# A change to a kernel

A Trainium2 kernel in raw Bass. Each change is traced through the code before it is run; then its result is given, and at the end why.

## The inputs

From the reference program:

~~~python
D_MODEL = 1024
BATCH = 1
SEQ = 128
DEPTH = 2
DEC_BATCH = 1
DEC_SEQ = 512
PAST_LEN = 128
GRID_W = 64
H_A = 4
DQK_A = 64
DV_A = 128
QK_W_A = H_A * 2 * DQK_A
W_A = H_A * DV_A
G_B = 4
DG_B = 64
W_B = G_B * DG_B
CHUNK_B = 128
H_C = 4
DK_C = 64
DV_C = 64
WK_C = H_C * DK_C
W_C = H_C * DV_C
CHUNK_C = 64
MIX_W = W_A + W_B + W_C
OFF_QA = 0
OFF_KA = OFF_QA + QK_W_A
OFF_VA = OFF_KA + QK_W_A
OFF_UB = OFF_VA + W_A
OFF_VB = OFF_UB + W_B
OFF_IC = OFF_VB + W_B
OFF_FC = OFF_IC + W_C
OFF_QC = OFF_FC + 2 * WK_C
OFF_GC = OFF_QC + 2 * WK_C
N_IN = OFF_GC + W_C
Q_BLOCK = 128
ROPE_THETA = 10000.0
N_EXP = 16
N_GROUP = 4
EXP_PER_GROUP = N_EXP // N_GROUP
TOP_K = 2
GROUP_TOP = 2
D_FF_E = 512
MOE_BLOCK = 128
LN_EPS = 1e-5
ALPHA = (2 * DEPTH) ** 0.25
BETA = (8 * DEPTH) ** -0.25
kernel_name = 'hybrid_diffusion_step'
_drawn_inputs = setup_inputs
def setup_inputs(seed: int = 0) -> dict:
    key = jax.random.key(seed)
    ks = jax.random.split(key, 26)
    f32 = jnp.float32
    nrm = lambda k, s: jax.random.normal(k, s, f32)
    return {
        'x_prompt': nrm(ks[0], (BATCH, SEQ, D_MODEL)),
        'x_sample': nrm(ks[1], (DEC_BATCH, DEC_SEQ, D_MODEL)),
        'c': nrm(ks[2], (DEC_BATCH, D_MODEL)),
        'cache_k': nrm(ks[3], (DEC_BATCH, DEPTH, PAST_LEN, H_A, 2, DQK_A)),
        'cache_v': nrm(ks[4], (DEC_BATCH, DEPTH, PAST_LEN, H_A, DV_A)),
        'state_hgrn': 0.5 * nrm(ks[5], (DEC_BATCH, DEPTH, 2, H_C, DK_C, DV_C)),
        'c_ctx': nrm(ks[6], (D_MODEL,)),
        'w_ada': 0.5 * D_MODEL ** -0.5 * nrm(ks[7], (DEPTH, D_MODEL, 6 * D_MODEL)),
        'b_ada': 0.02 * nrm(ks[8], (DEPTH, 6 * D_MODEL)),
        'w_in': D_MODEL ** -0.5 * nrm(ks[9], (DEPTH, D_MODEL, N_IN)),
        'w_out': BETA * MIX_W ** -0.5 * nrm(ks[10], (DEPTH, MIX_W, D_MODEL)),
        'diff_lambda': 0.1 * nrm(ks[11], (DEPTH, 4, DQK_A)),
        'attn_norm_g': 1.0 + 0.02 * nrm(ks[12], (DEPTH, DV_A)),
        'mlp_ln_g': 1.0 + 0.02 * nrm(ks[13], (DEPTH, W_B)),
        'mlp_ln_b': 0.02 * nrm(ks[14], (DEPTH, W_B)),
        'w_spatial': CHUNK_B ** -0.5 * nrm(ks[15], (DEPTH, G_B, CHUNK_B, CHUNK_B)),
        'b_spatial': 1.0 + 0.02 * nrm(ks[16], (DEPTH, G_B, CHUNK_B)),
        'hgrn_lb': nrm(ks[17], (2, DEPTH, WK_C)),
        'hgrn_norm_g': 1.0 + 0.02 * nrm(ks[18], (DEPTH, W_C)),
        'ln_g': 1.0 + 0.02 * nrm(ks[19], (DEPTH, 2, D_MODEL)),
        'ln_b': 0.02 * nrm(ks[20], (DEPTH, 2, D_MODEL)),
        'w_router': D_MODEL ** -0.5 * nrm(ks[21], (D_MODEL, N_EXP)),
        'router_bias': 0.01 * nrm(ks[22], (N_EXP,)),
        'w_gate': D_MODEL ** -0.5 * nrm(ks[23], (DEPTH, N_EXP, D_MODEL, D_FF_E)),
        'w_up': D_MODEL ** -0.5 * nrm(ks[24], (DEPTH, N_EXP, D_MODEL, D_FF_E)),
        'w_down': BETA * D_FF_E ** -0.5 * nrm(ks[25], (DEPTH, N_EXP, D_FF_E, D_MODEL)),
    }
def setup_inputs(seed=0):
    import zlib
    import numpy as np
    out = dict(_drawn_inputs(seed))
    spreads = {}
    factors = {'cache_k': 3.676,
     'cache_v': 3.416,
     'state_hgrn': 8.0,
     'diff_lambda': 5.68,
     'attn_norm_g': 30.709,
     'mlp_ln_g': 37.9,
     'mlp_ln_b': 39.354,
     'b_spatial': 37.042,
     'hgrn_norm_g': 40.309}
    for name, (base, spread) in spreads.items():
        noise = np.random.default_rng([zlib.crc32(name.encode()), seed]).standard_normal(out[name].shape)
        drawn = base * np.exp(spread * noise) if base else spread * noise
        out[name] = __import__('jax').numpy.asarray(drawn.astype(out[name].dtype))
    for name, factor in factors.items():
        out[name] = (out[name] * factor).astype(out[name].dtype)
    return out
~~~

## The kernel

This version passes the check below. Parts that the changes do not touch are left out, as marked.

~~~python
import math
from contextlib import ExitStack
import concourse.bass as bass
from concourse import mybir
from concourse.alu_op_type import AluOpType as ALU
ACT = mybir.ActivationFunctionType
AXX = mybir.AxisListType.X
F32 = mybir.dt.float32
I32 = mybir.dt.int32
U8 = mybir.dt.uint8
P = 128
D = 1024
DEPTH = 2
NT = 5
T = NT * P
KD = D // P
NIN = 3584
HA = 4
DQ = 64
SCALE = DQ ** -0.5
HC = 4
JOBS = [0, 2, 1, 3]
UNITS = [
    [(10, 0, 0), (11, 1, 1), (12, 2, 2), (13, 3, 3), (14, 4, 4), (15, 5, 6), (16, 7, 8)],
    *[[(n, 0, 0), (n + 1, 1, 1), (n + 2, 2, 2), (n + 3, 3, 4), (n + 4, 5, 6), (n + 5, 7, 8)] for n in (17, 23, 29)]]
LEVELS = [64, 32, 16, 8, 4, 2, 1]
NL = len(LEVELS)
GB = 4
NE = 16
DFF = 512
OVB = 9
NB = NE + OVB
NEG = 1e30
ALPHA = (2 * DEPTH) ** 0.25
EPS = 1e-5
W = 512
SLOT = KD * W
COLS = {"F": 2304, "Q": 2816, "I": 2048, "G": 3328, "UV": 1536, "VA": 1024, "KA": 512, "QA": 0}
N_PJ, N_PJA, N_PJV = 45, 35, 10
N_TR, N_VAR = 6 * NT, 2 + 3 * NT
SLABS = [3, 2]
C_ID, C_TRI, C_W4, C_W16, C_E128, C_IOTA, C_TOK, C_COS, C_SIN, C_SCAN, C_END = (
    0, 128, 384, 388, 404, 420, 548, 553, 809, 1065, 1710)
def nth(l, per, n):
    return l * per + n
def loadsA(l, j, uses):
    return l * (192 if j == 2 else 176) + (16 + 16 * uses + (16 if j == 2 else 0))
def lam_init(l):
    return 0.8 - 0.6 * math.exp(-0.3 * l)
def build_program(nc, A):
    with ExitStack() as ctx:
        def sb(name, shape, dt=F32):
            return ctx.enter_context(nc.sbuf_tensor("sb_" + name, shape, dt))
        def sem(name):
            return ctx.enter_context(nc.semaphore(name))
        def dram(name, shape):
            return nc.dram_tensor(name, shape, F32, kind="Internal").ap()
# ... lines 58 to 74 left out
        psum = ctx.enter_context(nc.psum_tensor("psum", [P, 4096], F32))
        ident = cst[:, C_ID:C_ID + P]
        def nat(u):
            return x[:, u % 5, (u // 5) * 512:(u // 5) * 512 + 512]
        ar = arena
        def view(off, n, pattern=None, **kw):
            v = ar[:, off:off + n]
            return v.rearrange(pattern, **kw) if pattern else v
        HG = 5120
# ... lines 84 to 86 left out
        BW = NT * (P + 1)
# ... lines 88 to 95 left out
        AT = view(HG + 12825, 2560, "p (r h t) -> p r h t", r=2, h=2)
        AT2 = view(HG + 12825, 2560)
        S = view(HG + 15385, 1792, "p (r s e) -> p r s e", r=2, s=7)
# ... lines 99 to 131 left out
        mrow2 = [view(SLOT, W), view(SLOT + W, W), view(HG + 5632, W)]
# ... lines 133 to 135 left out
        def slotA(j):
            return wA[:, j * SLOT:(j + 1) * SLOT]
        def slotB(j):
            return ar[:, wB + j * SLOT:wB + (j + 1) * SLOT]
        def bank(i, n=512):
            return psum[:, i * 512:i * 512 + n]
# ... lines 142 to 145 left out
        def sm(n):
            o[0] += n
            return small[:, o[0] - n:o[0]]
# ... lines 149 to 157 left out
        nmx, negm = sm(2), sm(40)
# ... lines 159 to 173 left out
        R = [view(25884 + 80 * i, 80, "p (t e) -> p t e", t=NT) for i in range(12)]
        chosen = view(25884, 80)
        before = view(27300, 96)
# ... lines 177 to 186 left out
        lb_exp = sem("lb_exp")
        lbs_ready = sem("lbs_ready")
        landedA = [sem(f"landedA{j}") for j in range(3)]
        landedB = [sem(f"landedB{j}") for j in range(3)]
        landed_m, landed_h = sem("landed_m"), [sem("landed_h0"), sem("landed_h1")]
        row_mm, row_sum, bias2_in, m25_out = sem("row_mm"), sem("row_sum"), sem("bias2_in"), sem("m25_out")
        x_ready, x_spilled, x_back = sem("x_ready"), sem("x_spilled"), sem("x_back")
        m01_in, m2_in, prm_in, ln1_in = sem("m01_in"), sem("m2_in"), sem("prm_in"), sem("ln1_in")
        m34_in, m5_in, ln2_in, kv_in = sem("m34_in"), sem("m5_in"), sem("ln2_in"), sem("kv_in")
        h_ready, tr_done, tr_evac = sem("h_ready"), sem("tr_done"), sem("tr_evac")
        pj_done, pjA, pjV = sem("pj_done"), sem("pjA_evac"), sem("pjV_evac")
        f_ready, g_ready, k_ready = sem("f_ready"), sem("g_ready"), sem("k_ready")
        D_ready, E_ready, Q_ready, K_ready = sem("D_ready"), sem("E_ready"), sem("Q_ready"), sem("K_ready")
# ... lines 200 to 205 left out
        r_ready, r_tr, r_evac = sem("r_ready"), sem("r_tr"), sem("r_evac")
        sc_done, nm_ready, p_ready, pd_ready = sem("sc_done"), sem("nm_ready"), sem("p_ready"), sem("pd_ready")
# ... lines 208 to 226 left out
            ("sp", nc.sync), ("pe", nc.tensor), ("act", nc.scalar), ("gp", nc.gpsimd), ("dve", nc.vector))}
        PRE = 2
        def until(eng, signal, n):
            eng.wait_ge(signal, n)
            eng.sem_inc(passed[eng.engine], 1)
        def in_block(l, c0, w=W):
            return bass.AP(A["w_in"].tensor, l * (D * NIN) + c0, [[NIN, P], [P * NIN, KD], [1, w]])
        def out_block(l, c0):
            return bass.AP(A["w_out"].tensor, l * (D * D) + c0, [[D, P], [P * D, KD], [1, W]])
        def gate_up(name, l, e):
            return bass.AP(A[name].tensor, (l * NE + e) * (D * DFF), [[DFF, P], [P * DFF, KD], [1, DFF]])
        def down(l, e):
            return bass.AP(A["w_down"].tensor, (l * NE + e) * (D * DFF), [[D, P], [P * D, 4], [1, D]])
        def rows(name, off, n):
            return bass.AP(A[name].tensor, off, [[0, P], [1, n]])
        def mod_rows(l, m, n):
            return bass.AP(mod_dram.tensor, l * (12 * D) + m * D, [[0, P], [6 * D, 2], [1, n * D]])
        def s3(v, k=KD):
            return v.rearrange("p (k c) -> p k c", k=k)
        def ada_piece(slab, q):
            l, c0 = slab * 4 * W // (6 * D), slab * 4 * W % (6 * D)
            return bass.AP(A["w_ada"].tensor, l * (6 * D * D) + 2 * q * (P * 6 * D) + c0,
                           [[6 * D, P], [P * 6 * D, 2], [1, 4 * W]])
        def ada_bias(slab, g):
            return bass.AP(A["b_ada"].tensor, slab * 4 * W + g * W, [[0, 32], [1, W]])
        def mod_out_rows(slab, g):
            l, c0 = slab * 4 * W // (6 * D), slab * 4 * W % (6 * D)
            return bass.AP(mod_dram.tensor, l * (12 * D) + c0 + g * W, [[6 * D, 2], [1, W]])
        slots4, landed4 = [slotA(0), slotA(1), slotA(2), slotM], landedA + [landed_m]
        pieces = [slotA(0), slotM]
        block = ctx.enter_context(nc.Block())
        @block.sync
        def _(sp):
# ... lines 260 to 264 left out
            for l in range(DEPTH):
                order = ["F", "Q", "I", "UV", "VA", "KA", "QA"]
                for b, nm in enumerate(order):
# ... lines 268 to 273 left out
                    if nm == "I":
                        sp.dma_start(dst[:, :, 0:256], in_block(l, COLS["I"], 256)).then_inc(landedA[2], 16)
                        sp.dma_start(dst[:, :, 256:512], in_block(l, COLS["G"], 256)).then_inc(landedA[2], 16)
                    else:
                        sp.dma_start(dst, in_block(l, COLS[nm])).then_inc(landedA[b % 3], 16)
                    if b == 0:
                        if l == 0:
                            sp.wait_ge(mod_out, 64)
                        else:
                            sp.wait_ge(m25_out, 64 * SLABS[0])
                        sp.sem_inc(passed[sp.engine], 1)
                        sp.wait_ge(lbs_ready, 1)
                        sp.sem_inc(passed[sp.engine], 1)
                        sp.dma_start(ishift.rearrange("p y m d -> p y (m d)"), mod_rows(l, 0, 2)).then_inc(m01_in, 16)
                for half in range(2):
                    b = 7 + half
                    until(sp, pj_done, nth(l, N_PJ, 5 * (b - 2)))
                    sp.dma_start(s3(slotA(b % 3)), out_block(l, half * W)).then_inc(landedA[b % 3], 16)
                until(sp, pj_done, nth(l, N_PJ, 35))
                for i in range(4 * SLABS[l]):
                    if i >= 2:
                        until(sp, row_mm, nth(l, 12, i - 1))
                    sp.dma_start(s3(pieces[i % 2], 2), ada_piece(3 * l + 1 + i // 4, i % 4)).then_inc(landed_h[i % 2], 16)
                until(sp, pj_done, nth(l, N_PJ, N_PJ))
                with sp.Fori(0, NE // 2) as i:
                    for p in range(2):
                        slot, landed = ((slotA, landedA), (slotB, landedB))[p]
                        until(sp, gate_done, nth(l, NE, i * 2 + p + PRE - 1))
                        sp.dma_start(s3(slot(0)), gate_up("w_gate", l, i * 2 + p)).then_inc(landed[0], 16)
                        until(sp, up_done, nth(l, NE, i * 2 + p + PRE - 1))
                        sp.dma_start(s3(slot(1)), gate_up("w_up", l, i * 2 + p)).then_inc(landed[1], 16)
                        until(sp, y_done, nth(l, 2 * NE, i * 4 + 2 * p + 2))
                        sp.dma_start(s3(slot(2), 4), down(l, i * 2 + p)).then_inc(landed[2], 16)
                until(sp, pos_ready, l + 1)
                nov = sp.value_load(novi[0:1, :], min_val=0, max_val=OVB)
# ... lines 309 to 329 left out
            until(sp, out_y, 16 * NT)
            until(sp, out_k, 16 * DEPTH)
            until(sp, out_v, 16 * DEPTH)
            until(sp, out_s, 128 * DEPTH)
        @block.tensor
        def _(pe):
            def ada_products(slot, q, b):
                w = s3(slot, 2)
                for kk in range(2):
                    k = 2 * q + kk
                    for g in range(4):
                        mm = pe.matmul(bank(b)[32 * g:32 * g + 32, :], condW[:, k, :], w[:, kk, g * W:(g + 1) * W],
                                       start=k == 0, stop=k == KD - 1)
                return mm
            pe.wait_ge(cond_ready, 1)
            for q in range(4):
                pe.wait_ge(landed4[q], 16)
                ada_products(slots4[q], q, 0).then_inc(ada_mm, 1)
            pe.wait_ge(consts, 16 * 5)
            pe.sem_inc(gate_done, PRE)
# ... lines 350 to 353 left out
            for l in range(DEPTH):
                def tile_transposes(n, chunks):
                    for half in range(2):
                        if n > 0:
                            pe.wait_ge(tr_evac, nth(l, N_TR, 2 * n - 1 + half))
                        for q in range(4):
                            mm = pe.transpose(bank(6 + half)[:, q * P:(q + 1) * P], chunks[4 * half + q], ident)
                        mm.then_inc(tr_done, 1)
# ... lines 362 to 365 left out
                def bank_free(n):
                    if 3 <= n < N_PJA + 3:
                        pe.wait_ge(pjA, nth(l, N_PJA, n - 2))
                    elif n >= N_PJA + 3:
                        pe.wait_ge(pjV, nth(l, N_PJV, n - 2 - N_PJA))
                def landed(b):
                    pe.wait_ge(landedA[b % 3], loadsA(l, b % 3, b // 3 + 1))
                def features_unit(b, c):
                    w, n = s3(slotA(b % 3)), 5 * b + c
                    bank_free(n)
                    for cc_ in ([c] if c < 4 else range(4)):
                        out, tok = ((bank(n % 3), slice(P, T)) if c < 4
                                    else (bank(n % 3)[:, cc_ * P:(cc_ + 1) * P], slice(0, P)))
                        for k in range(KD):
                            mm = pe.matmul(out, w[:, k, cc_ * P:(cc_ + 1) * P], hT[:, k, tok],
                                           start=k == 0, stop=k == KD - 1)
                    mm.then_inc(pj_done, 1)
                def unit_part(n, ks):
                    b, t = n // 5, n % 5
                    w = s3(slotA(b % 3))
                    for k in ks:
                        mm = pe.matmul(bank(n % 3), hT[:, k, t * P:(t + 1) * P], w[:, k, :],
                                       start=k == 0, stop=k == KD - 1)
                    return mm
# ... lines 390 to 393 left out
                def U(h):
                    return psum[:, (3 + 2 * h) * 512:(3 + 2 * h) * 512 + T]
                for ci, c in enumerate(JOBS):
                    def projections(place):
                        for n, first, second in UNITS[ci]:
                            if first == place:
                                if n % 5 == 0:
                                    landed(n // 5)
                                bank_free(n)
                                unit_part(n, range(0, 4))
                            if second == place:
                                unit_part(n, range(4, KD)).then_inc(pj_done, 1)
# ... lines 406 to 463 left out
                for u in range(10):
# ... lines 465 to 468 left out
                    if u >= 2:
                        pe.wait_ge(r_evac, nth(l, 10, u - 1))
                    for q in range(4):
                        mm = pe.transpose(bank(7 if u % 2 else 6)[:, q * P:(q + 1) * P], nat(u)[:, q * P:(q + 1) * P], ident)
# ... lines 473 to 480 left out
                def region(n):
                    return psum[:, (n % 2) * 1536:(n % 2) * 1536 + 1280]
                def keys(t):
                    return (640, 768, [5]) if t == 0 else (0, 640, list(range(5)))
                def scores(n):
                    t, h = n // 4, n % 4
                    k0, k1, _ = keys(t)
                    if n >= 2:
                        pe.wait_ge(at_evac, nth(l, 20, n - 1))
                    parts = ([(0, 0, P), (1, 0, P)] if t == 0 else
                             [(0, 512, 640), (0, 0, 512), (1, 384, 640), (1, 0, 384)])
                    for i, (m, a, b) in enumerate(parts):
                        r = slice(64 * m, 64 * m + 64)
                        if i == len(parts) - 1:
                            pe.wait_ge(sc_first, nth(l, 20, n + 1))
                        mm = pe.matmul(region(n)[:, m * 640 + a:m * 640 + b], qT[r, h, t * P:(t + 1) * P],
                                       kT[r, h, k0 + a:k0 + b], start=True, stop=True)
                        if i == 0:
                            mm.then_inc(sc_first, 1)
                    mm.then_inc(sc_done, 1)
                def probs_v(n):
                    t, h = n // 4, n % 4
                    pe.wait_ge(at_evac, nth(l, 20, n + 1))
                    if h == 0 and t:
                        pe.wait_ge(oa_evac, nth(l, NT, t))
                    vs = keys(t)[2]
                    for i, s_ in enumerate(vs):
                        mm = pe.matmul(bank(6)[:, h * P:(h + 1) * P], pdT[:, n % 2, i * P:(i + 1) * P],
                                       vv[s_][:, h * P:(h + 1) * P], start=i == 0, stop=i == len(vs) - 1)
                    mm.then_inc(pv_done, 1)
                pe.wait_ge(r_evac, nth(l, 10, 10))
                pe.wait_ge(kv_in, nth(l, 32, 32))
                pe.wait_ge(pjA, nth(l, N_PJA, N_PJA))
                pe.wait_ge(sp_used, l + 1)
                def row_products(n):
                    if n >= 4 * SLABS[l]:
                        return
                    pe.wait_ge(landed_h[n % 2], l * 96 + 16 * (n // 2 + 1))
                    if n % 4 == 0 and n:
                        pe.wait_ge(row_sum, nth(l, 3, n // 4))
                    ada_products(pieces[n % 2], n % 4, 7).then_inc(row_mm, 1)
                scores(0)
                for n in range(20):
                    if n + 1 < 20:
                        scores(n + 1)
                    if n:
                        probs_v(n - 1)
                    row_products(n)
                    pe.wait_ge(pd_ready, nth(l, 20, n + 1))
                    for i in range(len(keys(n // 4)[2])):
                        mm = pe.transpose(region(n)[:, i * P:(i + 1) * P], pd[:, n % 2, i * P:(i + 1) * P], ident)
                    mm.then_inc(at_tr, 1)
                probs_v(19)
                pe.wait_ge(mix_ready, l + 1)
                for t in range(NT):
                    tile_transposes(NT + t, [oa[:, t, k * P:(k + 1) * P] for k in range(4)]
                                    + [uv[:, t, k * P:(k + 1) * P] for k in range(2)]
                                    + [oc[:, t, k * P:(k + 1) * P] for k in range(2)])
                landed(7)
                landed(8)
                def router(t):
                    pe.wait_ge(h_ready, nth(l, 2 * NT, NT + t + 1))
                    tile_transposes(2 * NT + t, [hh[:, t % 2, k * P:(k + 1) * P] for k in range(KD)])
                    pe.wait_ge(tr_evac, nth(l, N_TR, 4 * NT + 2 * t + 2))
                    for k in range(KD):
                        mm = pe.matmul(bank(3)[:, t * NE:(t + 1) * NE], hTt[:, k, :], rw[:, k, :],
                                       start=k == 0, stop=k == KD - 1)
                    mm.then_inc(rt_mm, 1)
# ... lines 549 to 564 left out
                pe.matmul(bank(4)[:, 0:96], cst[:, C_TRI + P:C_TRI + 2 * P], before, start=True, stop=False)
                pe.matmul(bank(4)[:, 0:80], cst[:, C_TRI:C_TRI + P], chosen, start=False, stop=True).then_inc(rank_mm, 1)
                pe.wait_ge(at_ready, l + 1)
                for a in range(2 * NT):
# ... lines 569 to 572 left out
                    def tokens_in(p):
                        pe.wait_ge(xg_in[p], l * 128 + i * 16 + 16)
                        if p:
                            pe.wait_ge(xT_dve, nth(l, NE // 2, i + 1))
                        for half in range(2):
                            for q in range(4):
                                k = 4 * half + q
                                mm = pe.transpose(bank(6 + half)[:, q * P:(q + 1) * P], xg[p][:, k * P:(k + 1) * P], ident)
                            mm.then_inc(xT_done, 1)
                    def weights(p, j):
                        base = loadsA(l, j, 3) if p == 0 else l * 128
                        pe.wait_ge((landedA, landedB)[p][j], base + i * 16 + 16)
                        return (slotA, slotB)[p](j)
                    def hidden(p, j, done):
                        w = s3(weights(p, j))
                        for k in range(KD):
                            mm = pe.matmul(bank(2 * p + j), xgT[p][:, k, :], w[:, k, :], start=k == 0, stop=k == KD - 1)
                        mm.then_inc(done, 1)
                    def turn_hidden(p):
                        pe.wait_ge(a_ready, nth(l, NE, i * 2 + p + 1))
                        for q in range(4):
                            mm = pe.transpose(bank(6 + p)[:, q * P:(q + 1) * P], av[p][:, q * P:(q + 1) * P], ident)
                        mm.then_inc(aT_done, 1)
                    def outputs(p, half):
                        w = s3(weights(p, 2), 4)
                        for k in range(4):
                            mm = pe.matmul(bank(4 + half), aT[p][:, k, :], w[:, k, half * W:(half + 1) * W],
                                           start=k == 0, stop=k == 3)
                        mm.then_inc(y_done, 1)
# ... lines 602 to 664 left out
        def _(act):
# ... lines 666 to 680 left out
            act.activation(lbx, lbx, ACT.Exp)
            act.activation(lams, lams, ACT.Exp).then_inc(lb_exp, 1)
            for l in range(DEPTH):
                act.dma_start(ag, rows("attn_norm_g", l * 128, 128)).then_inc(prm_in, 16)
# ... lines 685 to 691 left out
                act.dma_start(x_dram.rearrange("(t p) d -> p t d", p=P), x[:]).then_inc(x_spilled, 16)
                def tile_evac(n, dst):
                    for half in range(2):
                        act.wait_ge(tr_done, nth(l, N_TR, 2 * n + half + 1))
                        act.activation(dst[:, 4 * half:4 * half + 4, :],
                                       bank(6 + half).rearrange("p (k t) -> p k t", k=4), ACT.Copy).then_inc(tr_evac, 1)
                for t in range(NT):
                    tile_evac(t, hT[:, :, t * P:(t + 1) * P])
                def unit_ready(n):
                    act.wait_ge(pj_done, nth(l, N_PJ, n + 1))
                    return bank(n % 3)
# ... lines 703 to 728 left out
                for ci, c in enumerate(JOBS):
# ... lines 730 to 738 left out
                    for j in range(NL):
                        act.wait_ge(D_ready, nth(l, 32, 8 * ci + j + 1))
                        act.activation(Eb[:, j % 2], Eb[:, j % 2], ACT.Exp).then_inc(E_ready, 1)
                        if j and j - 1 in at:
                            projected(at[j - 1])
                    act.wait_ge(Q_ready, nth(l, 32, 8 * ci + 6))
                    act.wait_ge(K_ready, nth(l, 32, 8 * ci + 6))
                    beta = bsum[:, ci % 2, :, 1:P + 1] if c < 2 else bsum[:, ci % 2, :, 0:P]
                    act.activation(Eb[:, 1].rearrange("p (w t) -> p w t", w=NT), beta, ACT.Exp).then_inc(E_ready, 1)
                    projected(at[6])
                    act.wait_ge(D_ready, nth(l, 32, 8 * ci + 8))
                    act.activation(Eb[:, 0], Eb[:, 0], ACT.Exp).then_inc(E_ready, 1)
                    act.activation(eB[:, c, :], bsum[:, ci % 2, :, P], ACT.Exp).then_inc(E_ready, 1)
                    act.wait_ge(ke_t, nth(l, 4, ci + 1))
                    act.activation(KEn.rearrange("p w d -> p (w d)"), psum[:, 1536:1536 + T], ACT.Copy).then_inc(ke_evac, 1)
                    projected(at[8])
                    if c >= 2:
                        act.wait_ge(s_ready, nth(l, 4, ci + 1))
                        for h in range(2):
                            for dr in range(2):
                                dst = bass.AP(A["new_s"].tensor, l * 32768 + (dr * 16384 + (c - 2 + c - 2 + h) * 4096), [[64, 64], [1, 64]])
                                act.dma_start(dst, S[64 * h:64 * h + 64, dr, (1, 0)[dr], 64 * h:64 * h + 64]).then_inc(out_s, 16)
                act.wait_ge(o_mm, nth(l, 4, 4))
                act.dma_start(kT[:, :, 0:P], bass.AP(A["kcT"].tensor, l * 65536, [[512, P], [P, 4], [1, P]])).then_inc(kv_in, 16)
                for u in range(10):
                    act.wait_ge(r_tr, nth(l, 10, u + 1))
                    t = u % 5
                    if u < 5:
                        k0 = 640 if t == 0 else t * P
                        dst = kT[:, :, k0:k0 + P]
                    else:
                        dst = qT[:, :, t * P:(t + 1) * P]
                    act.activation(dst, bank(7 if u % 2 else 6).rearrange("p (h t) -> p h t", h=HA), ACT.Copy).then_inc(r_evac, 1)
                for s_ in range(SLABS[l]):
                    for g in range(4):
                        act.dma_start(mrow2[s_][32 * g:32 * g + 32, :], ada_bias(3 * l + 1 + s_, g)).then_inc(bias2_in, 16)
                act.wait_ge(out_k, l * 16 + 16)
                act.dma_start(x[:], x_dram.rearrange("(t p) d -> p t d", p=P)).then_inc(x_back, 16)
                def exps(n):
                    nk = P if n < 4 else T
                    act.wait_ge(nm_ready, nth(l, 20, n + 1))
                    for m in range(2):
                        a = act.activation(Pb[:, n % 2, m, 0:nk], psum[:, (n % 2) * 1536 + m * 640:(n % 2) * 1536 + m * 640 + nk],
                                           ACT.Exp, bias=negm[:, 2 * n + m:2 * n + m + 1], scale=SCALE,
                                           accum_out=Z[:, 2 * n + m:2 * n + m + 1])
                    a.then_inc(p_ready, 1)
                exps(0)
                for n in range(20):
                    nk = P if n < 4 else T
                    if n + 1 < 20:
                        exps(n + 1)
                    act.wait_ge(at_tr, nth(l, 20, n + 1))
                    if n >= 2:
                        act.wait_ge(pv_done, nth(l, 20, n - 1))
                    act.activation(pdT[:, n % 2, 0:nk], psum[:, (n % 2) * 1536:(n % 2) * 1536 + nk], ACT.Copy).then_inc(at_evac, 1)
                    if n in (6, 10, 14) and n // 4 <= SLABS[l]:
                        s_ = n // 4 - 1
                        act.wait_ge(row_sum, nth(l, 3, s_ + 1))
                        for g in range(4):
                            act.dma_start(mod_out_rows(3 * l + 1 + s_, g), mrow2[s_][32 * g:32 * g + 2, :]).then_inc(m25_out, 16)
                act.wait_ge(m25_out, l * 192 + 64 * SLABS[l])
                act.wait_ge(pv_done, nth(l, 20, 20))
                act.wait_ge(out_v, l * 16 + 16)
                act.dma_start(gate_mod[:], mod_rows(l, 2, 1)).then_inc(m2_in, 16)
                act.wait_ge(mix_ready, l + 1)
                act.dma_start(lnb[:, 0, :], rows("ln_g", l * 2048, D)).then_inc(ln1_in, 16)
                act.dma_start(lnb[:, 1, :], rows("ln_b", l * 2048, D)).then_inc(ln1_in, 16)
# ... lines 806 to 820 left out
                with act.Fori(0, NE // 2) as i:
                    for p in range(2):
                        if p:
                            act.wait_ge(xT_done, nth(l, 2 * NE, i * 4 + 4 + 2 * PRE))
                            act.activation(xgT[1], psum[:, 3072:4096].rearrange("p (k t) -> p k t", k=KD), ACT.Copy).then_inc(xT_act, 1)
                        act.wait_ge(gate_done, nth(l, NE, i * 2 + p + 1 + PRE))
                        act.activation(sg[p], bank(2 * p), ACT.Silu).then_inc(sg_ready, 1)
                    for p in range(2):
                        act.wait_ge(aT_done, nth(l, NE, i * 2 + p + 1))
                        act.activation(aT[p], bank(6 + p).rearrange("p (k t) -> p k t", k=4), ACT.Copy).then_inc(aT_ready, 1)
                    act.wait_ge(yA_evac, nth(l, NE, i * 2 + 2))
                    act.dma_start(bass.AP(exp_dram.tensor, i * (2 * P * D), [[D, P], [1, D]]), yb[0]).then_inc(y_stored[0], 16)
                    for half in range(2):
                        act.wait_ge(y_done, nth(l, 2 * NE, i * 4 + 3 + half + 2 * PRE))
                        if half == 0:
                            act.wait_ge(y_stored[1], l * 128 + i * 16 + 16)
                        act.activation(yb[1][:, half * W:(half + 1) * W], bank(4 + half), ACT.Copy).then_inc(yB_evac, 1)
                    act.wait_ge(yB_evac, nth(l, NE, i * 2 + 2 + 2))
                    act.dma_start(bass.AP(exp_dram.tensor, i * (2 * P * D) + P * D, [[D, P], [1, D]]), yb[1]).then_inc(y_stored[1], 16)
# ... lines 840 to 842 left out
                with act.Fori(0, OVB) as j:
                    with act.If(nov > j):
                        act.wait_ge(ov_pe, l * (6 * OVB) + j * 6 + 7)
                        act.activation(xgT[0], psum[:, 3072:4096].rearrange("p (k t) -> p k t", k=KD), ACT.Copy).then_inc(ov_act, 1)
                        act.wait_ge(ov_pe, l * (6 * OVB) + j * 6 + 8)
                        act.activation(sg[0], bank(0), ACT.Silu).then_inc(ov_act, 1)
                        act.wait_ge(ov_pe, l * (6 * OVB) + j * 6 + 10)
                        act.activation(aT[0], bank(6).rearrange("p (k t) -> p k t", k=4), ACT.Copy).then_inc(ov_act, 1)
                        act.wait_ge(ov_pe, l * (6 * OVB) + j * 6 + 12)
                        until(act, ov_st, l * (16 * OVB) + j * 16 + 16)
                        act.activation(yb[0], psum[:, 2048:3072], ACT.Copy).then_inc(ov_act, 1)
                        act.wait_ge(ov_act, l * (4 * OVB) + j * 4 + 4)
                        act.dma_start(bass.AP(exp_dram.tensor, j * (P * D) + NE * P * D, [[D, P], [1, D]]), yb[0]).then_inc(ov_st, 16)
# ... lines 856 to 864 left out
                for t in range(NT):
                    act.wait_ge(rstd_ready, nth(l, N_VAR, 3 + 2 * NT + t))
                    act.activation(x[:, t, :], x[:, t, :], ACT.Identity, bias=nmr[:, t:t + 1],
                                   scale=rstd[:, t:t + 1]).then_inc(centred, 1)
        @block.gpsimd
        def _(gp):
# ... lines 871 to 878 left out
            for l in range(DEPTH):
                until(gp, x_ready, nth(l, NT, NT))
                def inv_sqrt(n, dst, src):
                    until(gp, var_ready, nth(l, N_VAR, n))
                    gp.tensor_tensor(dst, src, mhalf[:, 0:dst.shape[1]], ALU.pow).then_inc(rstd_ready, 1)
                def add_shift(t):
                    until(gp, scaled, nth(l, NT, t + 1))
                    gp.tensor_tensor(x[:, t, :], x[:, t, :], lnb[:, 1, :], ALU.add).then_inc(x_ready, 1)
# ... lines 887 to 975 left out
        def _(v):
            dr_ = v.drain
            def tt(out, a, b, op=ALU.mult):
                return v.tensor_tensor(out, a, b, op)
            def ts(out, a, s1, s2=None, op0=ALU.mult, op1=ALU.add):
                return v.tensor_scalar(out, a, s1, None, op0) if s2 is None else v.tensor_scalar(out, a, s1, s2, op0, op1)
            def stt(out, a, s, b, op0, op1):
                return v.scalar_tensor_tensor(out, a, s, b, op0, op1)
# ... lines 984 to 1025 left out
            for l in range(DEPTH):
                def modulated(dst, t, m):
                    y = 0 if t == 0 else 1
                    stt(dst, m[:, y, 1, :], 1.0, x[:, t, :], ALU.add, ALU.mult)
                    dr_()
                    return tt(dst, dst, m[:, y, 0, :], ALU.add)
# ... lines 1032 to 1050 left out
                def w5(ap):
                    return ap.rearrange("p (w t) -> p w t", w=NT)
                def distance(ci, c, j, dst):
                    m = LEVELS[j]
                    nb = P // (2 * m)
                    b0 = 1 if c < 2 else 0
                    beta = bsum[:, ci % 2, :, b0:b0 + P].rearrange("p w (b u m) -> p w b u m", b=nb, u=2)
                    out = dst.rearrange("p (w b u m) -> p w b u m", w=NT, b=nb, u=2)
                    mid = bsum[:, ci % 2, :, 1:P + 1].rearrange("p w (b u m) -> p w b u m", b=nb, u=2)[:, :, :, 0, m - 1:m]
                    midb = mid.to_broadcast([P, NT, nb, m])
                    tt(out[:, :, :, 1, :], beta[:, :, :, 1, :], midb, ALU.subtract)
                    return tt(out[:, :, :, 0, :], midb, beta[:, :, :, 0, :], ALU.subtract)
# ... lines 1063 to 1085 left out
                for ci, c in enumerate(JOBS):
# ... lines 1087 to 1097 left out
                    dr_()
                    ts(gpad[:, :, 1:P + 1], w5(kf[:, c]), omlb[:, c:c + 1], lb[:, c:c + 1]).then_inc(f_ready, 1)
                    dr_()
                    ts(kf[:, c], kf[:, c], nomlb[:, c:c + 1], omlb[:, c:c + 1]).then_inc(k_ready, 1)
                    v.wait_ge(g_ready, nth(l, 4, ci + 1))
                    v.tensor_tensor_scan(bsum2[:, ci % 2], cst[:, C_SCAN:C_SCAN + BW], gpad2, 0.0, ALU.mult, ALU.add)
# ... lines 1104 to 1110 left out
                    def take(j):
                        mk = masks[:, 0 if j == 0 else dr * NL + j, :].unsqueeze(1).to_broadcast([P, NT, P])
                        for h in range(2):
                            dr_()
                            until(v, lv_mm, nth(l, 64, 16 * ci + 2 * j + h + 1))
                            v.copy_predicated(w5(AT[:, dr, h, :]), mk,
                                              w5(psum[:, (3 + 2 * h) * 512:(3 + 2 * h) * 512 + T])).then_inc(lv_acc, 1)
                    if ci == 0:
                        v.wait_ge(pjA, nth(l, N_PJA, 10))
# ... lines 1120 to 1150 left out
                    if dr == 1:
                        for h in range(2):
                            v.wait_ge(o_mm, nth(l, 4, 2 * pair + h + 1))
                            c0 = (3 + 2 * h) * 512
                            v.tensor_copy(oc[:, :, (2 * pair + h) * 64:(2 * pair + h) * 64 + 64],
                                          w5(psum[:, c0:c0 + T])[:, :, 64 * h:64 * h + 64]).then_inc(o_evac, 1)
                sq = view(HG + 8345, 1280, "p (t c) -> p t c", t=NT)
                sq4 = view(HG + 8345, 1280, "p (t h e) -> p (t h) e", t=NT, h=HC)
# ... lines 1159 to 1179 left out
                dr_()
                tt(oc, oc, ig[:, :, 256:512])
                def maxima(n):
                    nk = P if n < 4 else T
                    v.wait_ge(sc_done, nth(l, 20, n + 1))
                    c0 = (n % 2) * 1536
                    v.tensor_reduce(nmx, psum[:, c0:c0 + 1280].rearrange("p (m k) -> p m k", m=2)[:, :, 0:nk], AXX, ALU.max)
                    dr_()
                    ts(negm[:, 2 * n:2 * n + 2], nmx, -SCALE).then_inc(nm_ready, 1)
                    dr_()
                sqa = view(HG + 13824 + 2560, 512)
                def heads(ap):
                    return ap.rearrange("p (h e) -> p h e", h=HA)
                def rms_normalised(t):
                    v.wait_ge(rstd_ready, nth(l, N_VAR, 3 + t))
                    tt(heads(oa[:, t, :]), heads(oa[:, t, :]), rsa[:, 4 * t:4 * t + 4].unsqueeze(2).to_broadcast([P, HA, P]))
                    dr_()
                    return tt(heads(oa[:, t, :]), heads(oa[:, t, :]), ag.unsqueeze(1).to_broadcast([P, HA, P]))
                dr_()
                maxima(0)
                v.wait_ge(bias2_in, l * 192 + 64 * SLABS[l])
                for n in range(20):
                    nk = P if n < 4 else T
                    if n and n % 4 == 0 and n // 4 <= SLABS[l]:
                        v.wait_ge(row_mm, nth(l, 12, n))
                        m_ = mrow2[n // 4 - 1]
                        tt(m_, m_, bank(7), ALU.add).then_inc(row_sum, 1)
                    v.wait_ge(p_ready, nth(l, 20, n + 1))
                    v.reciprocal(rZ[:, 2 * n:2 * n + 2], Z[:, 2 * n:2 * n + 2])
                    dr_()
                    stt(cc[:, n:n + 1], Z[:, 2 * n:2 * n + 1], lamn_l, rZ[:, 2 * n + 1:2 * n + 2], ALU.mult, ALU.mult)
                    dr_()
                    if n >= 2:
                        v.wait_ge(at_tr, nth(l, 20, n - 1))
                    stt(pd[:, n % 2, 0:nk], Pb[:, n % 2, 1, 0:nk], cc[:, n:n + 1], Pb[:, n % 2, 0, 0:nk],
                        ALU.mult, ALU.add).then_inc(pd_ready, 1)
                    if n + 1 < 20:
                        maxima(n + 1)
                    if n % 4 == 0 and n or n == 19:
                        t = n // 4 - (n < 19)
                        until(v, pv_done, nth(l, 20, 4 * t + 4))
                        rz0 = rZ[:, 8 * t:8 * t + 8].rearrange("p (h m) -> p h m", h=HA)[:, :, 0:1]
                        dr_()
                        tt(heads(oa[:, t, :]), heads(bank(6)), rz0.to_broadcast([P, HA, P])).then_inc(oa_evac, 1)
                        dr_()
                        tt(sqa, oa[:, t, :], oa[:, t, :])
# ... lines 1226 to 1234 left out
                def variance(t):
                    dr_()
                    v.bn_aggr(mv[:, t, :], stats[:, t, :, :].rearrange("p s f -> p (s f)"))
                    dr_()
                    ts(mv[:, t, 1:2], mv[:, t, 1:2], EPS, None, ALU.add)
                    dr_()
                    v.sem_inc(var_ready, 1)
                def normalised(n, t):
                    v.wait_ge(rstd_ready, nth(l, N_VAR, n + t))
                    ts(x[:, t, :], x[:, t, :], mv[:, t, 0:1], rstd[:, t:t + 1], ALU.subtract, ALU.mult)
                    dr_()
                    return tt(x[:, t, :], x[:, t, :], lnb[:, 0, :])
                def moe_input(t):
                    normalised(3 + NT, t)
                    dr_()
                    tt(x[:, t, :], x[:, t, :], lnb[:, 1, :], ALU.add)
                    dr_()
                    if t >= 2:
                        v.wait_ge(tr_done, nth(l, N_TR, 4 * NT + 2 * (t - 1)))
                        v.wait_ge(h_stored[t % 2], (l * 48 if t % 2 == 0 else l * 32) + 16 * (t // 2))
                    modulated(hh[:, t % 2, :], t, shift2).then_inc(h_ready, 1)
# ... lines 1256 to 1280 left out
                def over(v1, n=NE):
                    return v1.unsqueeze(1).to_broadcast([P, NT, n])
                def each_of(vt, n=NE):
                    return vt.to_broadcast([P, NT, n])
# ... lines 1285 to 1288 left out
                def col(i):
                    return s4[:, :, i]
                def f(i):
                    return g4[i].rearrange("p t g -> p (t g)")
# ... lines 1293 to 1305 left out
                def first_best(val, n, wts, best, eq_, onehot):
                    v.tensor_reduce(best, val, AXX, ALU.max)
                    dr_()
                    tt(eq_, val, best.unsqueeze(2).to_broadcast([P, NT, n]), ALU.is_equal)
                    dr_()
                    tt(eq_, eq_, over(wts, n))
                    dr_()
                    v.tensor_reduce(best, eq_, AXX, ALU.max)
                    dr_()
                    tt(onehot, eq_, best.unsqueeze(2).to_broadcast([P, NT, n]), ALU.is_equal)
                    dr_()
# ... lines 1317 to 1429 left out
                def times_g(t):
                    v.wait_ge(centred, nth(l, NT, t + 1))
                    tt(x[:, t, :], x[:, t, :], lnb[:, 0, :]).then_inc(scaled, 1)
# ... lines 1433 to 1485 left out
def kernel(**inputs):
# ... lines 1487 to 1511 left out
    A = {}
    for name in arrays:
        arrays[name] = np.ascontiguousarray(arrays[name])
        A[name] = nc.dram_tensor(name, list(arrays[name].shape), mb.dt.from_np(arrays[name].dtype), kind="ExternalInput").ap()
    for name, shape in outs.items():
        A[name] = nc.dram_tensor(name, list(shape), mb.dt.float32, kind="ExternalOutput").ap()
# ... lines 1518 to 1524 left out
~~~

## The check

Each version is built for the chip and then run in the instruction-level simulator with its race detector on. The run must end, and the outputs must be finite and agree with the reference within bounds. A version can fail by a data race, a semaphore race, a deadlock, NaN or inf, wrong values, a read of memory that it has not written, or a refusal by the build. The simulator fills memory that was never written with NaN and refuses most reads of bytes that still belong to an earlier tile. The race detector takes semaphore waits and drains, with what follows from them, as order. Queue order serves between TensorE's matmuls and transposes, except in the row-tile case below; on another engine it does not order a compute instruction's write after an earlier compute instruction's read, whatever the distance. It also counts as data races, when nothing orders them, two engines on one PSUM bank and 32-partition quadrant, reads included; two matmuls from different row tiles of one tiling mode into one bank and quadrant; and two Pool instructions in which different Q7 cores both read or both write the same 16 partitions, the cores being counted from each operand's start partition. A wait on an engine's compute instruction covers its earlier compute instructions. Most reads of SBUF or PSUM bytes last written under another tensor's name are refused, padding included.

## Change 1, to the kernel above

~~~diff
--- before.py
+++ after.py
@@ -39,6 +39,9 @@
 N_PJ, N_PJA, N_PJV = 45, 35, 10
 N_TR, N_VAR = 6 * NT, 2 + 3 * NT
 SLABS = [3, 2]
+HALVES = [range(n + (n + 1) // 5 - (n % 5 == 4), n + 1 + (n + 1) // 5) for n in range(20)]
+def slab_end(s):
+    return next(n for n in range(20) if HALVES[n][-1] >= 8 * s + 7)
 C_ID, C_TRI, C_W4, C_W16, C_E128, C_IOTA, C_TOK, C_COS, C_SIN, C_SCAN, C_END = (
     0, 128, 384, 388, 404, 420, 548, 553, 809, 1065, 1710)
 def nth(l, per, n):
@@ -295,6 +298,7 @@
                         until(sp, row_mm, nth(l, 12, i - 1))
                     sp.dma_start(s3(pieces[i % 2], 2), ada_piece(3 * l + 1 + i // 4, i % 4)).then_inc(landed_h[i % 2], 16)
                 until(sp, pj_done, nth(l, N_PJ, N_PJ))
+                until(sp, m25_out, l * 192 + 64 * SLABS[l])
                 with sp.Fori(0, NE // 2) as i:
                     for p in range(2):
                         slot, landed = ((slotA, landedA), (slotB, landedB))[p]
@@ -333,9 +337,9 @@
             until(sp, out_s, 128 * DEPTH)
         @block.tensor
         def _(pe):
-            def ada_products(slot, q, b):
+            def ada_products(slot, q, b, parts=(0, 1)):
                 w = s3(slot, 2)
-                for kk in range(2):
+                for kk in parts:
                     k = 2 * q + kk
                     for g in range(4):
                         mm = pe.matmul(bank(b)[32 * g:32 * g + 32, :], condW[:, k, :], w[:, kk, g * W:(g + 1) * W],
@@ -512,24 +516,29 @@
                 pe.wait_ge(kv_in, nth(l, 32, 32))
                 pe.wait_ge(pjA, nth(l, N_PJA, N_PJA))
                 pe.wait_ge(sp_used, l + 1)
-                def row_products(n):
-                    if n >= 4 * SLABS[l]:
+                def row_products(h):
+                    if h >= 8 * SLABS[l]:
                         return
-                    pe.wait_ge(landed_h[n % 2], l * 96 + 16 * (n // 2 + 1))
-                    if n % 4 == 0 and n:
-                        pe.wait_ge(row_sum, nth(l, 3, n // 4))
-                    ada_products(pieces[n % 2], n % 4, 7).then_inc(row_mm, 1)
+                    n = h // 2
+                    if h % 2 == 0:
+                        pe.wait_ge(landed_h[n % 2], l * 96 + 16 * (n // 2 + 1))
+                        if n % 4 == 0 and n:
+                            pe.wait_ge(row_sum, nth(l, 3, n // 4))
+                    mm = ada_products(pieces[n % 2], n % 4, 7, (h % 2,))
+                    if h % 2:
+                        mm.then_inc(row_mm, 1)
                 scores(0)
                 for n in range(20):
                     if n + 1 < 20:
                         scores(n + 1)
-                    if n:
-                        probs_v(n - 1)
-                    row_products(n)
                     pe.wait_ge(pd_ready, nth(l, 20, n + 1))
                     for i in range(len(keys(n // 4)[2])):
                         mm = pe.transpose(region(n)[:, i * P:(i + 1) * P], pd[:, n % 2, i * P:(i + 1) * P], ident)
                     mm.then_inc(at_tr, 1)
+                    if n:
+                        probs_v(n - 1)
+                    for h_ in HALVES[n]:
+                        row_products(h_)
                 probs_v(19)
                 pe.wait_ge(mix_ready, l + 1)
                 for t in range(NT):
@@ -768,7 +777,8 @@
                         dst = kT[:, :, k0:k0 + P]
                     else:
                         dst = qT[:, :, t * P:(t + 1) * P]
-                    act.activation(dst, bank(7 if u % 2 else 6).rearrange("p (h t) -> p h t", h=HA), ACT.Copy).then_inc(r_evac, 1)
+                    act.activation(dst, bank(7 if u % 2 else 6).rearrange("p (h t) -> p h t", h=HA), ACT.Copy,
+                                   scale=1.0 if u < 5 else SCALE).then_inc(r_evac, 1)
                 for s_ in range(SLABS[l]):
                     for g in range(4):
                         act.dma_start(mrow2[s_][32 * g:32 * g + 32, :], ada_bias(3 * l + 1 + s_, g)).then_inc(bias2_in, 16)
@@ -779,24 +789,28 @@
                     act.wait_ge(nm_ready, nth(l, 20, n + 1))
                     for m in range(2):
                         a = act.activation(Pb[:, n % 2, m, 0:nk], psum[:, (n % 2) * 1536 + m * 640:(n % 2) * 1536 + m * 640 + nk],
-                                           ACT.Exp, bias=negm[:, 2 * n + m:2 * n + m + 1], scale=SCALE,
+                                           ACT.Exp, bias=negm[:, 2 * n + m:2 * n + m + 1],
                                            accum_out=Z[:, 2 * n + m:2 * n + m + 1])
                     a.then_inc(p_ready, 1)
+                def slab_out(s_):
+                    act.wait_ge(row_sum, nth(l, 3, s_ + 1))
+                    for g in range(4):
+                        act.dma_start(mod_out_rows(3 * l + 1 + s_, g), mrow2[s_][32 * g:32 * g + 2, :]).then_inc(m25_out, 16)
                 exps(0)
                 for n in range(20):
                     nk = P if n < 4 else T
-                    if n + 1 < 20:
-                        exps(n + 1)
                     act.wait_ge(at_tr, nth(l, 20, n + 1))
                     if n >= 2:
                         act.wait_ge(pv_done, nth(l, 20, n - 1))
                     act.activation(pdT[:, n % 2, 0:nk], psum[:, (n % 2) * 1536:(n % 2) * 1536 + nk], ACT.Copy).then_inc(at_evac, 1)
-                    if n in (6, 10, 14) and n // 4 <= SLABS[l]:
-                        s_ = n // 4 - 1
-                        act.wait_ge(row_sum, nth(l, 3, s_ + 1))
-                        for g in range(4):
-                            act.dma_start(mod_out_rows(3 * l + 1 + s_, g), mrow2[s_][32 * g:32 * g + 2, :]).then_inc(m25_out, 16)
-                act.wait_ge(m25_out, l * 192 + 64 * SLABS[l])
+                    if n + 1 < 20:
+                        exps(n + 1)
+                    for s_ in range(2):
+                        if n == slab_end(s_) + 2:
+                            slab_out(s_)
+                if SLABS[l] == 3:
+                    slab_out(2)
+                act.wait_ge(m25_out, l * 192 + 128)
                 act.wait_ge(pv_done, nth(l, 20, 20))
                 act.wait_ge(out_v, l * 16 + 16)
                 act.dma_start(gate_mod[:], mod_rows(l, 2, 1)).then_inc(m2_in, 16)
@@ -1183,10 +1197,8 @@
                     nk = P if n < 4 else T
                     v.wait_ge(sc_done, nth(l, 20, n + 1))
                     c0 = (n % 2) * 1536
-                    v.tensor_reduce(nmx, psum[:, c0:c0 + 1280].rearrange("p (m k) -> p m k", m=2)[:, :, 0:nk], AXX, ALU.max)
-                    dr_()
-                    ts(negm[:, 2 * n:2 * n + 2], nmx, -SCALE).then_inc(nm_ready, 1)
-                    dr_()
+                    v.tensor_reduce(negm[:, 2 * n:2 * n + 2], psum[:, c0:c0 + 1280].rearrange("p (m k) -> p m k", m=2)[:, :, 0:nk],
+                                    AXX, ALU.max, negate=True).then_inc(nm_ready, 1)
                 sqa = view(HG + 13824 + 2560, 512)
                 def heads(ap):
                     return ap.rearrange("p (h e) -> p h e", h=HA)
@@ -1200,10 +1212,6 @@
                 v.wait_ge(bias2_in, l * 192 + 64 * SLABS[l])
                 for n in range(20):
                     nk = P if n < 4 else T
-                    if n and n % 4 == 0 and n // 4 <= SLABS[l]:
-                        v.wait_ge(row_mm, nth(l, 12, n))
-                        m_ = mrow2[n // 4 - 1]
-                        tt(m_, m_, bank(7), ALU.add).then_inc(row_sum, 1)
                     v.wait_ge(p_ready, nth(l, 20, n + 1))
                     v.reciprocal(rZ[:, 2 * n:2 * n + 2], Z[:, 2 * n:2 * n + 2])
                     dr_()
@@ -1215,6 +1223,10 @@
                         ALU.mult, ALU.add).then_inc(pd_ready, 1)
                     if n + 1 < 20:
                         maxima(n + 1)
+                    for s_ in range(SLABS[l]):
+                        if n == min(slab_end(s_) + 1, 19):
+                            v.wait_ge(row_mm, nth(l, 12, 4 * (s_ + 1)))
+                            tt(mrow2[s_], mrow2[s_], bank(7), ALU.add).then_inc(row_sum, 1)
                     if n % 4 == 0 and n or n == 19:
                         t = n // 4 - (n < 19)
                         until(v, pv_done, nth(l, 20, 4 * t + 4))
~~~

### Trace

1. The diff, in order.
 - `HALVES` and `slab_end` are new host tables.
 - SP gains `until(sp, m25_out, l * 192 + 64 * SLABS[l])` before the expert loads.
 - `ada_products` gains `parts`. `row_products` works in halves on bank 7, with `landed_h`, `row_sum` and `row_mm`.
 - PE moves `probs_v(n - 1)` and the row work behind the transposes of `pd`.
 - ACT scales `qT` by `SCALE` in its evacuation, and `exps` drops its scale.
 - ACT runs `exps(n + 1)` after the `pdT` copy. The `mrow2` stores become `slab_out`, with a third call after the loop, and the wait on `m25_out` becomes `l * 192 + 128`.
 - DVE writes `negm` directly with a negated reduce, dropping `nmx` and two drains. The `mrow2` adds move later.

2. Tables. `HALVES[0]` = {0}, `[3]` = {3}, `[4]` = {4,5}, `[5]` = {6}, `[9]` = {10,11}, `[10]` = {12}, `[14]` = {16,17}, `[15]` = {18}, `[19]` = {22,23}. All 24 halves appear once and in order. The last element is `n + (n+1)//5`, so `slab_end` gives 6 (half 7), 13 (half 15) and 19 (half 23). The adds fall on n = 7, 14 and 19.

3. Do split halves keep the accumulation right? Half 0 runs k = 0 with `start` for four g, each in its own 32-partition quadrant. Half 1 runs k = 1, and k = 7 comes in half 7. The transposes and scores between them write banks 0 to 5, and `probs_v` writes bank 6. The Trainium skill's PSUM page limits a clear to one bank and the written quadrants, so bank 7 keeps its bits.

4. Is a piece reloaded too early? `row_mm` is incremented only on the odd half. SP waits for `row_mm` at i - 1 before load i, so piece 0 is reloaded only after half 1. The `landed_h` totals are 6 loads of 16 per parity, 96, equal to `l * 96`. No early reload exists.

5. Bank 7 against DVE. At n = 7 DVE waits `row_mm` 4 (half 7, PE n = 6) and adds. Half 8, at PE n = 7, waits `row_sum` 1. At n = 14 the pair is `row_mm` 8, with half 16 waiting `row_sum` 2. At n = 19 the add waits `row_mm` 12 and precedes `mix_ready`, which gates the next transposes into bank 7. In layer 1, two slabs give `row_mm` 16 and 20, and halves from 16 return at once. PE and DVE never share the bank unordered.

6. Can the reorder deadlock? First trips: PE does scores(0), scores(1), then waits `pd_ready` 1. That needs `p_ready` 1 from exps(0), which needs `nm_ready` 1 from `maxima(0)`. ACT n = 0 waits `at_tr` 1, copies `pdT`, then runs exps(1) after maxima(1). PE n = 1 does scores(2) on `at_evac` 1, waits `pd_ready` 2, transposes, and then does probs_v(0).
 Middle, n = 7: scores(8) needs `at_evac` 7 from ACT n = 6. DVE does pd(7), maxima(8), then the add on `row_mm` 4, already issued at PE n = 6. Half 8 then proceeds.
 Group end, n = 4: DVE waits `pv_done` 4, which probs_v(3) gives at PE n = 4 behind `at_tr` 5. probs_v(4) at PE n = 5 waits `oa_evac` 1, and no link leads back to it.
 Last, n = 19: `row_mm` 12 follows probs_v(18). ACT waits `at_tr` 20 and `pv_done` 18 and evacuates, then probs_v(19) runs. DVE then gets `pv_done` 20. slab_out(0) at ACT n = 8 and slab_out(1) at n = 15 need adds made at DVE n = 7 and 14. The chain runs through.

7. Region reuse. scores(n + 1) waits `at_evac` n, which follows transposes(n - 1), themselves behind `pd_ready` n and so behind exps(n - 1) and maxima(n - 1). `pd` is still guarded by `at_tr` n - 1 and `pdT` by `pv_done` n - 1. Regions occupy banks 0–2 and 3–5, so simultaneous work on opposite parities collides nowhere.

8. Numerics. `qT` carries 0.125, so the scores are already scaled. `negm` is minus the maximum, and Exp adds it with scale 1. This equals the old expression. The reduce writes [P, 2] to SBUF from one PSUM input, a legal form for DVE. `nm_ready` fires at the completion of that reduce, so ACT sees landed values.

9. Do the dropped drains expose DVE pairs? In the printed lines, after `maxima(n + 1)` come the `mrow2` add, a reciprocal into fresh columns, or a drain before the `oa` product. None touches bytes the reduce touched. `mrow2` itself came by DMA under the `bias2_in` wait. Those drains are not missed.

10. Now `m25_out`. Each slab_out issues four DMAs of 16 from ACT, 64 per slab. In layer 0 slab_out(0) is issued at n = 8, slab_out(1) at n = 15, slab_out(2) after the loop, total 192. Directly after comes `act.wait_ge(m25_out, l * 192 + 128)`. Does anything order the first eight completions before the last four are issued? slab_out waits only on `row_sum`, a DVE count made at the adds, which says nothing of earlier stores. The only other `m25_out` waits are on SP, for the full 192, and no printed ACT wait reads their result before this point. So twelve DMAs share one semaphore in flight while a wait asks for 128. Four increments of slab 2 plus four from the others meet it as well as the intended eight.

11. Does the DMA queue order close that? The Trainium skill's DMA page says completion is not FIFO per issuing engine, and warns that two DMAs in flight sharing one semaphore let a later one fill the count. So it does not. The consequence is real: `gate_mod` loads `mod_rows(l, 2, 1)`, columns 2048–3071, which slab 3l + 1 = 1 wrote (c0 = 2048), and the 128 does not prove that slab landed. Before the change the wait was for all 192, which only all twelve could meet.

12. Layer 1: the total is 192 + 128 = 320 and the wait is 320, so every increment is required. Only layer 0 is exposed.

13. Source bytes of slab_out(2): `mrow2[2]` at HG + 5632 is no longer waited on by ACT before the output phase. SP's new wait guards the expert weight loads. Other writers of that stretch may be in omitted lines, so it stays undecided.

14. Weighing: schedule, banks, numerics and tables hold. The partial wait of 128 against 192 in flight in layer 0 is a wait that different increments can meet, present on every schedule as an ordering fault. The DRAM race on the mod rows is its consequence and ranks second. The forecast is a semaphore race on `m25_out`; what remains open is whether the detector treats stores of one queue as ordered.

Verdict before the run: it fails with a semaphore race (chance of passing: 14 in 100).

### Result

The version failed with a semaphore race.

~~~text
SemaphoreRace: Activation (I-4829) waits for semaphore $125 m25_out >= 128, which can be met by Activation (I-4750) (incremented it to 16), Activation (I-4751) (incremented it to 32), Activation (I-4752) (incremented it to 48), Activation (I-4753) (incremented it to 64), Activation (I-4797) (incremented it to 80), Activation (I-4798) (incremented it to 96), Activation (I-4799) (incremented it to 112), Activation (I-4800) (incremented it to 128) and also by Activation (I-4797) (incremented it to 80), Activation (I-4798) (incremented it to 96), Activation (I-4799) (incremented it to 112), Activation (I-4800) (incremented it to 128), Activation (I-4823) (incremented it to 144), Activation (I-4824) (incremented it to 160), Activation (I-4825) (incremented it to 176), Activation (I-4826) (incremented it to 192): on hardware the wait may pass after either.
~~~

## Trying a fix

Step 10 found it. I-4823 to I-4826 are the four stores of `slab_out(2)`; they can replace I-4750 to I-4753 in the count of 128. The repair must put those increments behind the wait; moving the wait up keeps the third slab's landing unwaited on ACT.

~~~diff
--- before.py
+++ after.py
@@ -809,7 +809,7 @@
                         if n == slab_end(s_) + 2:
                             slab_out(s_)
+                act.wait_ge(m25_out, l * 192 + 128)
                 if SLABS[l] == 3:
                     slab_out(2)
-                act.wait_ge(m25_out, l * 192 + 128)
                 act.wait_ge(pv_done, nth(l, 20, 20))
                 act.wait_ge(out_v, l * 16 + 16)
~~~

Only eight stores precede the wait in layer 0, so 128 needs all of them, and the last four are ordered after it. SP still takes the full 192, and layer 1 still takes 320. No cyclic wait appears, since the earlier stores depend on nothing later. The remaining risk is `mrow2[2]`: a left-out writer may reuse its bytes before SP's wait. That open point lowers the odds moderately. Chance of passing: 82 in 100.

The patched version passed the check.

The run confirms that the race on `m25_out` is gone with no other fault reported; the patched version was not run on a chip. The patch cures the fault. The text before the run says that the repair must put those increments behind the wait; that is too strict, since a wait for all twelve stores, as before the change, would also close the count. It gives up one overlap: `slab_out(2)` now issues its stores only after the first eight have landed. The writer of `mrow2[2]` that the forecast fears is a guess at left-out lines, marked as open; the check reports no race there.

## Why change 1 failed

An increment that a wait did not count is safe when it is ordered after the wait, or after the increments that the wait did count. Slab 2's were ordered after neither, since completion is not FIFO per issuing engine, by the Trainium skill's DMA page. Before the change the wait asked for everything issued, so no store could stand in for another.

A chip is exposed too. By that page's rule for k, each store from two partitions likely uses two engines, so 14 of its 16 are posted at once. Twelve stores then post 168 before any data lands, and `gate_mod` could read old rows. The slab it reads was issued back at n = 8, so stale data may be rare (not run).

The trace in hindsight. The forecast was right, and step 10 decided it. Step 10 also says "The only other `m25_out` waits are on SP, for the full 192"; one of them, `until(sp, m25_out, l * 192 + 64 * SLABS[l])`, asks for 320 in layer 1. The finding is untouched. The result settles step 14's doubt for this wait: the increments of these stores, issued in turn by ACT, are not taken as ordered. The second fault, the DRAM race on the mod rows, cannot arise in the patched version, whose wait needs all eight stores of slabs 0 and 1. Step 5's claim that `mix_ready` follows the last add rests on left-out lines.

To carry over. When a wait on a semaphore asks for less than the total that may have arrived, look at each increment that it does not count. Such an increment is safe if it is ordered after the wait, or after the increments that the wait counts. If it is ordered after neither and, like these stores, adds as much as a counted one, it can replace a counted one, and the wait does not prove that the work it was meant to cover is done.
